# A change to a kernel

A Trainium2 kernel in raw Bass. Each change is traced through the code before it is run; then its result is given, and at the end why.

## The inputs

From the reference program:

~~~python
D_MODEL = 1024
BATCH = 1
SEQ = 256
DEPTH = 2
GRID_W = 64
CTX_LEN = 256
NORM_EPS = 1e-6
MLA_HEADS = 8
MLA_Q_RANK = 256
MLA_KV_RANK = 128
MLA_NOPE = 64
MLA_ROPE = 32
MLA_V = 64
MLA_WIDTH = MLA_HEADS * MLA_V
ROPE_BASE = 10000.0
Q_BLOCK = 128
POOL_WINDOWS = (2, 4, 8, 16)
POOL_WIDTH = 512
POOL_GROUP = POOL_WIDTH // len(POOL_WINDOWS)
GLA_HEADS = 4
GLA_DK = 64
GLA_DV = 128
GLA_KW = GLA_HEADS * GLA_DK
GLA_WIDTH = GLA_HEADS * GLA_DV
GLA_GATE_RANK = 16
GLA_TAU = 16.0
GLA_CHUNK = 64
N_BRANCH = 3
IN_NAMES = ('mla_q', 'mla_kv', 'mla_kr', 'mla_gate', 'pool_x', 'pool_gate',
            'gla_q', 'gla_k', 'gla_v', 'gla_af', 'gla_ab', 'gla_gate', 'merge')
IN_SIZES = (MLA_Q_RANK, MLA_KV_RANK, MLA_ROPE, MLA_WIDTH, POOL_WIDTH, POOL_WIDTH,
            GLA_KW, GLA_KW, GLA_WIDTH, GLA_GATE_RANK, GLA_GATE_RANK, GLA_WIDTH, N_BRANCH * D_MODEL)
D_IN = sum(IN_SIZES)
CHUNK = 64
N_LEFT_CHUNKS = 8
BAND = (N_LEFT_CHUNKS + 1) * CHUNK
HEAD_DIM = 64
def setup_inputs(seed=0):
    out = dict(first_inputs(seed))
    for name, value in second_inputs(seed + 1).items():
        if name != "x":
            out[name + "_2"] = value
    return out
def setup_inputs(seed=0):
    import zlib
    import numpy as np
    out = dict(_drawn_inputs(seed))
    spreads = {}
    factors = {'mla_q_norm': 8.0,
     'mla_kv_norm': 3.703,
     'gla_af_b': 3.636,
     'gla_ab_b': 3.651,
     'rg_b_a_2': 54.526,
     'rg_b_i_2': 27.386}
    for name, (base, spread) in spreads.items():
        noise = np.random.default_rng([zlib.crc32(name.encode()), seed]).standard_normal(out[name].shape)
        drawn = base * np.exp(spread * noise) if base else spread * noise
        out[name] = jnp.asarray(drawn.astype(out[name].dtype))
    for name, factor in factors.items():
        out[name] = (out[name] * factor).astype(out[name].dtype)
    return out
~~~

## The kernel

This version passes the check below. Parts that the changes do not touch are left out, as marked.

~~~python
import math
import concourse.bass as bass
from concourse import mybir
from contextlib import ExitStack
P = 128
D = 1024
KT = D // P
SEQ, CTX = 256, 256
TOK = CTX + SEQ
DEPTH = 2
QR, KVR = 256, 128
HEADS, NOPE, ROPE, VD = 8, 64, 32, 64
# ... lines 13 to 25 left out
def plan():
    at = 0
    for l in range(DEPTH):
        for name, n in (("mod", 12), ("win", 12), ("gv", 2), ("merge", 18), ("wout", 4)):
# ... lines 30 to 41 left out
    at = 0
# ... lines 43 to 58 left out
def stream():
    order, at = [], {}
    def group(name, plan, first, count):
        at[name] = len(order)
        order.extend(range(2 * plan + first, 2 * plan + first + count))
    group(("mod", 0), PLAN["mod", 0], 0, 16)
    for l in range(DEPTH):
        group(("win", l), PLAN["win", l], 0, 24)
# ... lines 67 to 70 left out
        group(("merge", l), PLAN["merge", l], 0, 36)
# ... lines 72 to 87 left out
STREAM, AT = stream()
BLOCK2 = AT["stick_qk"]
def slots():
    slot, nth, before, last, uses = [], [], [], {}, {}
# ... lines 92 to 102 left out
FILL = (0, 1, 2)
DOWN = (4, 5, 2, 3, 6, 7, 0, 1)
TAIL = 3
def program(nc, x_t, wstream, small, vecs, consts, rel, consts2, out_t):
# ... lines 107 to 113 left out
    with ExitStack() as ctx:
# ... lines 115 to 117 left out
        def sem(name):
            return ctx.enter_context(nc.semaphore(name))
# ... lines 120 to 124 left out
        at = 52 * KB_
# ... lines 126 to 202 left out
        RG = sb("RG", aA + 32 * KB_, KT, SEQ)
# ... lines 204 to 207 left out
        G = [ctx.enter_context(nc.psum_tensor(f"G{i}", [P, 512], f32)) for i in range(4)]
        S = [ctx.enter_context(nc.psum_tensor(f"S{i}", [P, 512], f32)) for i in range(2)]
        DB = [ctx.enter_context(nc.psum_tensor(f"D{i}", [P, 512], f32)) for i in range(2)]
        BANK = [*G, *S, *DB]
# ... lines 212 to 216 left out
        def hi_of(k):
            s = SLOT[k]
            return WH[:, s, :] if s < SLOTS else WHM[:, s - SLOTS, :]
# ... lines 220 to 249 left out
        hi_ready, lo_ready, halves_done = sem("hi_ready"), sem("lo_ready"), sem("halves_done")
# ... lines 251 to 254 left out
        g_ready, g_free = sem("g_ready"), sem("g_free")
        s_ready, s_free = sem("s_ready"), sem("s_free")
        d_ready, d_free = sem("d_ready"), sem("d_free")
# ... lines 258 to 262 left out
        turned, rowmax_ready, prob_ready, probn_ready, pt_ready, pv_done, av_free = (
            sem("turned"), sem("rowmax_ready"), sem("prob_ready"), sem("probn_ready"), sem("pt_ready"), sem("pv_done"), sem("av_free"))
# ... lines 265 to 289 left out
            def at(self, s):
                return self.n.get(s.name, 0)
# ... lines 292 to 302 left out
        def _(sp):
# ... lines 304 to 308 left out
            for k in range(SLOTS, HALVES):
                if BEFORE[k] is None:
                    sp.wait_ge(halves_done, AT["wout", 1] + 1)
                else:
                    sp.wait_ge(lo_ready, BEFORE[k] + 1)
# ... lines 314 to 319 left out
        def _(pool):
# ... lines 321 to 325 left out
            def sum_blocks(ready, blocks, ready_of):
                for b in range(4, blocks + 1, 2):
# ... lines 328 to 333 left out
            def post_sum(blocks):
                sum_blocks(msq_ready, blocks, lambda b: b)
# ... lines 336 to 343 left out
                    j = FB * i + f + 1
                    raw = HRAW[:, f % 3, :]
                    pool.wait_ge(hraw_ready, j)
                    p.tensor_copy(HH[:, f, :], raw).then_inc(hh_ready, 1)
                    pool.wait_ge(hh_ready, j)
                    p.tensor_tensor(HL[:, f, :], raw, HH[:, f, :].bitcast(f32), ALU.subtract).then_inc(hl_ready, 1)
            pool.dma_start(SW[:, :], small[0]).then_inc(small_in, 16)
            pool.wait_ge(layer_done, 1)
            pool.dma_start(SW[:, :], small[1]).then_inc(small_in, 16)
            pool.wait_ge(halves_done, AT["wout", 1] + 1)
            rel_q = rel.rearrange("p (h q) t -> p h q t", q=2)
            pool.dma_start(X[:, 0:6, CT], consts2).then_inc(bias_in, 16)
            pool.dma_start(BT[:, :, 0:P], rel_q[:, :, 0, 0:P]).then_inc(bias_in, 16)
            pool.dma_start(BT[:, :, P:TW], rel_q[:, :, 1, :]).then_inc(bias_in, 16)
            post_sum(6)
            pool.wait_ge(bias_in, 48)
            p.tensor_tensor(BT[:, :, 0:P], BT[:, :, 0:P], causal_neg[:, 0, 0:P].unsqueeze(1).to_broadcast([P, HEADS, P]), ALU.add)
            p.tensor_tensor(BT[:, :, P:TW], BT[:, :, P:TW], causal_neg[:, 1, :].unsqueeze(1).to_broadcast([P, HEADS, SEQ]),
                            ALU.add).then_inc(bt_ready, 1)
            pre_sum()
            post_sum(6)
            pre_sum()
            hidden(0)
            post_sum(4)
            pre_sum()
            for k in range(KT):
                pool.wait_ge(conv_hi, k + 1)
                p.tensor_tensor(CL[:, k, :], XC[:, k, :], CH[:, k, :].bitcast(f32), ALU.subtract).then_inc(conv_lo, 1)
            post_sum(6)
            pre_sum()
            hidden(1)
            post_sum(4)
        @block.tensor
        def _(pe):
            n = Count()
            blocks = Count()
            banks = Banks()
            mm = nc.tensor.matmul
            def product(out, pairs):
                for i, (w, x) in enumerate(pairs):
                    last = mm(out, w, x, start=i == 0, stop=i == len(pairs) - 1)
                return last
            def product3(out, k, terms):
                passes = [(w, a) for t, xh, xl in terms for w, a in ((hi_of(k), xh), (hi_of(k), xl), (lo_of(k), xh))
                          for w in [w[:, t * P:(t + 1) * P]]]
                return product(out, passes)
            def g_bank():
                b = blocks.next(g_free) - 1
                if b >= 4:
                    pe.wait_ge(g_free, b - 3)
                return G[b % 4]
            def d_bank():
                b = n.next(d_ready) - 1
                if b >= 2:
                    pe.wait_ge(d_free, b - 1)
                return DB[b % 2]
            def s_bank():
                b = n.next(s_ready) - 1
                if b >= 2:
                    pe.wait_ge(s_free, b - 1)
                return S[b % 2]
            def columns(k0, count, xh, xl, t, per_half=1, kts=KT):
                for i in range(count):
                    k = k0 + i
                    pe.wait_ge(lo_ready, k + 1)
                    for b in range(per_half):
                        last = product3(g_bank()[:, 0:t.stop - t.start], k,
                                        [(b * kts + j, xh[:, j, t], xl[:, j, t]) for j in range(kts)])
                    last.then_inc(halves_done, 1)
            def token_rows(k0, xh, xl, outs):
                for half in range(2):
                    k = k0 + half
                    pe.wait_ge(lo_ready, k + 1)
                    for rows_, bank in outs:
                        for j in range(4):
                            kt, cols = 4 * half + j, slice(j * 256, (j + 1) * 256)
                            for p, (x, w) in enumerate(((xh, hi_of(k)), (xl, hi_of(k)), (xh, lo_of(k)))):
# ... lines 421 to 426 stand in the diff
                    for i, k in enumerate(part):
                        if k % 2 == 0 or i == 0:
                            pe.wait_ge(sq_ready, n.next(sq_ready))
                        last = mm(bank[:, 0:t.stop - t.start], ones[:, 0:P], SQ[:, k, t], start=i == 0, stop=i == len(part) - 1)
                    last.then_inc(s_ready, 1)
            def transposes(src, count):
                bank = d_bank()
                for i in range(count):
                    last = nc.tensor.transpose(bank[:, i * P:(i + 1) * P], src[:, i * P:(i + 1) * P], ident)
                last.then_inc(d_ready, 1)
            def mod_half(k, i, bank, cr):
                pe.wait_ge(lo_ready, k + 1)
                for j in range(2):
                    kt = 2 * i + j
                    mm(bank[:, :], cr[:, kt, :], hi_of(k)[:, j * 512:(j + 1) * 512], start=kt == 0, stop=False)
                    last = mm(bank[:, :], cr[:, kt, :], lo_of(k)[:, j * 512:(j + 1) * 512], start=False, stop=kt == KT - 1)
                last.then_inc(halves_done, 1)
            def mod_turn(bank, col, row):
                for m in range(4):
                    last = mm(bank[:, 2 * (col + m):2 * (col + m) + 2], row[0:4, m * P:(m + 1) * P], SELT[0:4, :], start=True, stop=True)
                return last
            def mla_attention(l, units):
                first_qb, last = units[0][1], len(units) - 1
                pe.wait_ge(d_free, n.at(d_ready))
                k0 = AT["mod_rest"]
                def score(i):
                    h, qb, nk = units[i]
                    product(s_bank()[:, 0:nk], [(QB[0:QKD, h, qb * P:(qb + 1) * P], KB[0:QKD, h, 0:nk])]).then_inc(s_ready, 1)
                def turn(i):
                    pe.wait_ge(probn_ready, n.next(probn_ready))
                    for k in range(units[i][2] // P):
                        last_t = nc.tensor.transpose(DB[i % 2][:, k * P:(k + 1) * P], PR[:, i % 2, k * P:(k + 1) * P], ident)
                    last_t.then_inc(turned, 1)
                def weigh(i):
                    h, qb, nk = units[i]
                    if h % 2 == 0 and qb == first_qb:
                        pair = n.next(av_free) - 1
                        if pair >= 2:
                            pe.wait_ge(av_free, pair - 1)
                    bank = G[h // 2 % 2]
                    pe.wait_ge(pt_ready, n.next(pt_ready))
                    cols = slice((qb - first_qb) * P, (qb - first_qb + 1) * P)
                    b = VD * (h % 2)
                    product(bank[b:b + VD, cols], [(VM[:, k, h * VD:(h + 1) * VD], Z[:, Z_QLAT + i % 2, k * P:(k + 1) * P])
                                                   for k in range(nk // P)]).then_inc(pv_done, 1)
                def modulation(j):
                    if j % 4 == 0 and j:
                        pe.wait_ge(modrow_ready, 1 + j // 4)
                    mod_half(k0 + j, j % 4, G[2], CR1)
                def modulation_turn(c):
                    pe.wait_ge(modrow_ready, 1 + c + 1)
                    return mod_turn(G[3], 4 * c, MROW1[:, c % 2, :])
                for i in range(-2, len(units)):
                    if i + 2 <= last:
                        score(i + 2)
                    if 0 <= i + 1 <= last:
                        turn(i + 1)
                    if i >= 0:
                        weigh(i)
                    if l == 0 and i >= 0:
                        if i == 0:
                            pe.wait_ge(cl_ready, 2)
                        if i % 4 == 1 and i > 4:
                            modulation_turn(i // 4 - 1)
                        modulation(i)
                if l == 0:
                    modulation_turn(7).then_inc(sel_ready, 1)
            def first_block(l):
                t = AT_ if l == 0 else XT
                if l == 0:
                    pe.wait_ge(cl_ready, 1)
                    for c in range(4):
                        bank = g_bank()
                        for i in range(4):
                            mod_half(AT["mod", 0] + 4 * c + i, i, bank, CR0)
                    bank = g_bank()
                    pe.wait_ge(modrow_ready, 1)
                    for c in range(4):
# ... lines 505 to 510 stand in the diff
                for i in range(2):
                    token_rows(AT["gv", l] + 2 * i, XH, XL, [(slice(tb * P, (tb + 1) * P), g_bank()) for tb in range(4)])
                norm_sum([[0], [2, 3]], AT_)
                pe.wait_ge(lat_ready, n.next(lat_ready))
                pe.wait_ge(small_in, 16 * (l + 1))
                for h in range(HEADS):
                    product(d_bank()[0:QKD, 0:t.stop - t.start],
                            [(SW[:, SW_UQ + k * 768 + h * QKD:SW_UQ + k * 768 + (h + 1) * QKD], Z[:, Z_QLAT + k, t])
                             for k in range(2)]).then_inc(d_ready, 1)
                for h in range(HEADS):
                    product(d_bank()[0:NOPE, :], [(SW[:, SW_UK + h * NOPE:SW_UK + (h + 1) * NOPE], Z[:, Z_KV, :])]
                            ).then_inc(d_ready, 1)
                for tb in range(4):
                    product(d_bank()[:, :], [(Z[:, Z_KV, tb * P:(tb + 1) * P], SW[:, SW_UV:SW_UV + 512])]
                            ).then_inc(d_ready, 1)
                rot = C[KR:KR + ROPE, C_ROT:C_ROT + ROPE]
                product(d_bank()[KR:KR + ROPE, 0:SEQ], [(rot, Z[KR:KR + ROPE, Z_MISC, XT])]).then_inc(d_ready, 1)
                pe.wait_ge(qcopy_ready, n.next(qcopy_ready))
                for h in range(0, HEADS, 2):
                    product(d_bank()[KR:KR + ROPE, :].rearrange("p (h t) -> p h t", h=2),
                            [(rot, QB[KR:KR + ROPE, h:h + 2, XT])]).then_inc(d_ready, 1)
# ... lines 532 to 537 stand in the diff
                            ).then_inc(d_ready, 1)
                for d, row in ((0, AF), (1, AB)):
# ... lines 540 to 549 stand in the diff
                    for d in range(2):
                        c = order[d][step]
                        for j in range(2):
                            for e in range(2):
                                h = 2 * j + e
                                col = (2 * d + j) * P
                                last = mm(bank[e * GDK:(e + 1) * GDK, col:col + GDV],
                                          KDT[:, (2 * d + j) * NCH + c, e * GDK:(e + 1) * GDK],
                                          VG[:, c, h * GDV:(h + 1) * GDV], start=True, stop=True)
                    last.then_inc(d_ready, 1)
                pe.wait_ge(state_ready, n.next(state_ready))
                first = 0 if l == 0 else 2
                for j in range(2):
                    outs = [g_bank(), g_bank()]
                    for c in range(first, NCH):
                        cc = slice(c * GCH, (c + 1) * GCH)
                        for e in range(2):
                            r = slice(e * GDK, (e + 1) * GDK)
                            bank = d_bank()
                            for d in range(2):
                                last = mm(bank[:, d * P:(d + 1) * P], KTB[r, 2 * d + j, cc], QTB[r, 2 * d + j, cc], start=True, stop=True)
                            last.then_inc(d_ready, 1)
                        pe.wait_ge(gatt_ready, n.next(gatt_ready, 2))
                        for e in range(2):
                            r = slice(e * GDK, (e + 1) * GDK)
                            h = 2 * j + e
                            pairs = [(VG[:, c, h * GDV:(h + 1) * GDV], gatt(n.at(gatt_ready) // 2)[:, 2 * e + d, :]) for d in range(2)]
                            for d in range(2):
                                step = order[d].index(c) - 1
                                if step >= 0:
                                    pairs.append((ST[step][r, (2 * d + j) * P:(2 * d + j + 1) * P], QEB[r, 2 * d + j, cc]))
                            last = product(outs[e][:, (c - first) * GCH:(c - first + 1) * GCH], pairs)
                        last.then_inc(g_ready, 1)
                norm_sum([[0], [1], [2], [3]], t)
                pe.wait_ge(xn_ready, n.next(xn_ready))
                k0 = AT["merge", l]
                for b in range(3):
                    columns(k0 + 12 * b, 8, XH, XL, t)
                    pe.wait_ge(y_ready, n.next(y_ready))
                    columns(k0 + 12 * b + 8, 4, YH, YL, t, per_half=2, kts=4)
                pe.wait_ge(xn_ready, n.next(xn_ready))
                if l == 0:
                    columns(AT["wout", l], 8, XH, XL, t)
                    norm_sum([range(KT)], t)
            def take(b):
                if banks.take(b) > 1:
                    pe.wait_ge(bank_free[b], banks.n[b] - 1)
                return BANK[b]
            def column(k, bank, xh, xl, kts=range(KT)):
                pe.wait_ge(lo_ready, k + 1)
                last = product3(bank[:, 0:SEQ], k, [(kt, xh(kt), xl(kt)) for kt in kts])
                last.then_inc(halves_done, 1)
            def three_columns(k0, outs, xh, xl, kts, done):
                for h in range(3):
                    pe.wait_ge(lo_ready, k0 + h + 1)
                for i, kt in enumerate(kts):
                    yield kt
                    for h in range(3):
                        for p, (w, x) in enumerate(((hi_of(k0 + h), xh), (hi_of(k0 + h), xl), (lo_of(k0 + h), xh))):
                            last = mm(outs[h][:, 0:SEQ], w[:, kt * P:(kt + 1) * P], x(kt),
                                      start=i == 0 and p == 0, stop=i == KT - 1 and p == 2)
                        if i == KT - 1:
                            last.then_inc(halves_done, 1)
                done.append(1)
            def nh(kt):
                return XH2[:, kt, :]
            def nl(kt):
# ... lines 617 to 622 stand in the diff
                    column(k0 + i, take(banks.ring(ring)), nh, nl)
                bank = take(5)
                pe.wait_ge(acc_ready, n.next(acc_ready))
                mm(bank[:, 0:SEQ], ones[:, 0:P], PB_[:, :], start=True, stop=True).then_inc(sum_ready, 1)
            def post_sum_part(bank, first):
                pe.wait_ge(acc_ready, n.next(acc_ready))
                mm(bank[:, 0:SEQ], ones[:, 0:P], PB_[:, :], start=True, stop=False)
                for m in range(first, KT - 1):
                    pe.wait_ge(msq_ready, n.at(msq_ready) + m + 1)
                    mm(bank[:, 0:SEQ], ones[:, 0:P], SQ2[:, m, :], start=False, stop=False)
            def post_sum_end(bank):
                pe.wait_ge(msq_ready, n.next(msq_ready, KT))
                mm(bank[:, 0:SEQ], ones[:, 0:P], SQ2[:, KT - 1, :], start=False, stop=True).then_inc(sum_ready, 1)
            def last_column(k, bank, xh, xl):
                pe.wait_ge(lo_ready, k + 1)
                sums = None
                for kt in range(KT):
                    if kt == KT - 2:
                        sums = take(4)
                        post_sum_part(sums, 6)
                    for p, (w, x) in enumerate(((hi_of(k), xh), (hi_of(k), xl), (lo_of(k), xh))):
                        last = mm(bank[:, 0:SEQ], w[:, kt * P:(kt + 1) * P], x(kt), start=kt == 0 and p == 0, stop=kt == KT - 1 and p == 2)
                last.then_inc(halves_done, 1)
                post_sum_end(sums)
            def ffn(i):
                k0 = AT[f"gate_up{i}"]
                pre_normed(k0, RING)
                for h in range(4, 2 * FB):
                    column(k0 + h, take(banks.ring(RING)), nh, nl)
                k0 = AT[f"down{i}"]
                outs = {}
                for u in range(FB - TAIL):
                    pe.wait_ge(lo_ready, k0 + u + 1)
                    pe.wait_ge(hl_ready, FB * i + u + 1)
                    for m in range(KT):
                        if u == 0:
                            outs[m] = take(DOWN[m])
                        for p, (w, h) in enumerate(((hi_of(k0 + u), HH), (hi_of(k0 + u), HL), (lo_of(k0 + u), HH))):
                            last = mm(outs[m][:, 0:SEQ], w[:, m * P:(m + 1) * P], h[:, u, :], start=u == 0 and p == 0, stop=False)
                    last.then_inc(halves_done, 1)
                pe.wait_ge(hl_ready, FB * (i + 1))
                pe.wait_ge(lo_ready, k0 + FB)
                sums = None
                for m in range(KT):
                    if m == KT - 1:
                        sums = take(4)
                        post_sum_part(sums, 4)
                    for u in range(FB - TAIL, FB):
                        for p, (w, h) in enumerate(((hi_of(k0 + u), HH), (hi_of(k0 + u), HL), (lo_of(k0 + u), HH))):
                            last = mm(outs[m][:, 0:SEQ], w[:, m * P:(m + 1) * P], h[:, u, :], start=False, stop=u == FB - 1 and p == 2)
                        if m == KT - 1:
                            last.then_inc(halves_done, 1)
                    if m < KT - 1:
                        last.then_inc(down_ready, 1)
                post_sum_end(sums)
            def attention():
                k0 = AT["stick_qk"]
                pre_normed(k0, RING)
                done = {}
                def q_or_k(k, block, ring):
                    b = banks.ring(ring)
                    column(k, take(b), nh, nl)
                    done[block] = (b, banks.n[b])
                for j in range(4, 8):
                    q_or_k(k0 + j, 8 + j, RING)
                pe.wait_ge(r2_ready, n.next(r2_ready))
                bank = take(4)
                for tb in range(2):
                    last = nc.tensor.transpose(bank[:, tb * P:(tb + 1) * P], R2[:, tb * P:(tb + 1) * P], ident)
                last.then_inc(r2t_ready, 1)
                def v_rows(k, ring):
                    return [(slice(tb * P, (tb + 1) * P), take(banks.ring(ring))) for tb in range(2)]
                for i in range(2):
                    token_rows(AT["stick_v"] + 2 * i, XH2, XL2, v_rows(i, RING))
                def score(h, first, masked):
                    bank = take(4 + h % 2)
                    b, count = done[first + 4 + h // 2]
                    pe.wait_ge(bank_free[b], count)
                    r = slice(64 * (h % 2), 64 * (h % 2) + 64)
                    q, key = Z2[:, first + h // 2, :], Z2[:, first + 4 + h // 2, :]
                    if masked:
                        mm(bank[:, 0:TW], IDR[:, :], SNR[:, :], start=True, stop=False)
                    mm(bank[:, 0:P], q[r, 0:P], key[r, 0:P], start=not masked, stop=not masked)
                    mm(bank[:, P:TW], q[r, P:SEQ], key[r, :], start=not masked, stop=True).then_inc(score_ready, 1)
# ... lines 707 to 712 left out
                def weigh(h, v):
# ... lines 714 to 717 left out
                    mm(o[:, 0:SEQ], v[:, 0, h * 64:(h + 1) * 64], PT[:, h % 2, 0:SEQ], start=True, stop=False)
                    mm(o[:, P:SEQ], v[:, 1, h * 64:(h + 1) * 64], PT[:, h % 2, SEQ:TW], start=False, stop=True).then_inc(a_done, 1)
                def other_half():
                    for j in range(8):
                        q_or_k(AT["rel_qk"] + j, j, FILL)
                        yield
                    for i in range(2):
                        outs = v_rows(i, FILL)
                        for half in range(2):
                            k = AT["rel_v"] + 2 * i + half
                            pe.wait_ge(lo_ready, k + 1)
                            for rows_, bank in outs:
                                for j in range(4):
                                    kt, cols = 4 * half + j, slice(j * 256, (j + 1) * 256)
                                    for p, (x, w) in enumerate(((XH2, hi_of(k)), (XL2, hi_of(k)), (XH2, lo_of(k)))):
                                        last = mm(bank[:, 0:256], x[:, kt, rows_], w[:, cols],
                                                  start=kt == 0 and p == 0, stop=kt == KT - 1 and p == 2)
                            last.then_inc(halves_done, 1)
                            yield
                for b in (0, 1, 2, 3, 6, 7):
                    pe.wait_ge(bank_free[b], banks.n[b])
                fill = other_half()
                for i in range(-2, HEADS):
                    if i + 2 < HEADS:
                        score(i + 2, 8, True)
                    next(fill, None)
                    if 0 <= i + 1 < HEADS:
                        turn(i + 1)
                    if i % 4 == 2:
                        next(fill, None)
                    if i >= 0:
                        weigh(i, VS)
                for _ in fill:
                    pass
                for b in FILL:
                    pe.wait_ge(bank_free[b], banks.n[b])
                k0 = AT["attn_out"]
                outs = [take(b) for b in FILL]
                order_ = (4, 5, 6, 7, 0, 1, 2, 3)
                first3 = three_columns(k0, outs, lambda kt: AH[:, kt, :], lambda kt: AL[:, kt, :], order_, [])
                def out_part():
                    kt = next(first3, None)
                    if kt is not None:
                        pair = kt - 4 if kt >= 4 else kt + 4
                        pe.wait_ge(bank_free[3], rows_free + pair + 1)
                rows_free = banks.n[3] - 4
                for i in range(-2, HEADS):
                    if i + 2 < HEADS:
                        score(i + 2, 0, False)
                    if 0 <= i + 1 < HEADS:
                        turn(i + 1)
                    if i >= 4:
                        out_part()
                    if i >= 0:
                        weigh(i, VA)
                for _ in range(5):
                    out_part()
                for i in range(3, 7):
                    column(k0 + i, take((0, 1, 2, 6, 7)[i % 5]), lambda kt: AH[:, kt, :], lambda kt: AL[:, kt, :])
                last_column(k0 + 7, take(2), lambda kt: AH[:, kt, :], lambda kt: AL[:, kt, :])
            def recurrence():
                k0 = AT["rg_x"]
                pre_normed(k0, RING)
                for j in range(4, 8):
                    column(k0 + j, take(banks.ring(RING)), nh, nl)
                def gate(j):
                    k = AT["rg_gate"] + j if j < 2 else AT["rg_gate2"] + j - 2
                    column(k, take(banks.ring(RING)), nh, nl)
                def mixed(k, half):
                    pe.wait_ge(lo_ready, k + 1)
                    pe.wait_ge(conv_lo, 4 * half + 4)
                    for b in range(4):
                        kt = 4 * half + b // 2 * 2
                        last = product3(take(banks.ring(RING))[:, 0:SEQ], k,
                                        [(2 * b + j, CH[:, kt + j, :], CL[:, kt + j, :]) for j in range(2)])
                    last.then_inc(halves_done, 1)
                gate(0)
                gate(1)
                for i in range(4):
                    mixed(AT["rg_ai"] + i, i % 2)
                for j in range(2, KT):
# ... lines 799 to 804 stand in the diff
                    column(k0 + i, take(banks.ring(RING)), lambda kt: CH[:, kt, :], lambda kt: CL[:, kt, :])
                last_column(k0 + 7, take(banks.ring(RING)), lambda kt: CH[:, kt, :], lambda kt: CL[:, kt, :])
            pe.wait_ge(const_in, 32)
            for l in range(DEPTH):
                first_block(l)
            k0 = AT["wout", 1]
            for i in range(7):
                column(k0 + i, take(banks.ring(RING)), lambda kt: XH[:, kt, XT], lambda kt: XL[:, kt, XT])
            last_column(k0 + 7, take(banks.ring(RING)), lambda kt: XH[:, kt, XT], lambda kt: XL[:, kt, XT])
            attention()
            ffn(0)
            recurrence()
            ffn(1)
        @block.scalar
        def _(act):
            n = Count()
            blocks = Count()
            banks = Banks()
            split = Count()
            A = nc.scalar.activation
            def tables(name):
                nc.scalar.preload_act_table_set(name)
            def link(ins):
                ins.then_inc(act_step, 1)
                act.wait_ge(act_step, n.next(act_step))
            def s_bank():
                b = n.next(s_ready)
                act.wait_ge(s_ready, b)
                return S[(b - 1) % 2]
            def hi_upto(k):
                while split.at(hi_ready) <= min(k, HALVES - 1):
                    h = split.next(hi_ready) - 1
                    act.wait_ge(raw_in[SLOT[h]], 16 * NTH[h])
                    if BEFORE[h] is not None:
                        act.wait_ge(halves_done, BEFORE[h] + 1)
                    A(hi_of(h), raw_of(h), ACT.Copy).then_inc(hi_ready, 1)
            def rstd(width, t, out):
                bank = s_bank()
                w = t.stop - t.start
                A(out[:, 0:w], bank[:, 0:w], ACT.Ln, bias=EPS, scale=1.0 / width).then_inc(s_free, 1)
                act.wait_ge(s_free, n.next(s_free))
                A(out[:, 0:w], out[:, 0:w], ACT.Exp, scale=-0.5).then_inc(rstd_ready, 1)
            def square(src, t):
                for k in range(0, KT, 2):
                    A(SQ[:, k:k + 2, t], src[:, k:k + 2, t], ACT.Square).then_inc(sq_ready, 1)
            def steps(k0, count, evacuate=None):
                for i in range(count):
                    hi_upto(k0 + i + SLOTS)
                    if evacuate:
                        act.wait_ge(halves_done, k0 + i + 1)
                        evacuate(i)
            def copies(k0, count, buf, src_w, dst, off=0, func=ACT.Copy):
                base_ = blocks.at(g_free)
                def evacuate(i):
                    A(buf[:, i + off, dst], G[(base_ + i) % 4][:, 0:src_w], func).then_inc(g_free, 1)
                steps(k0, count, evacuate)
                blocks.next(g_free, count)
            def upper(dst, src, t, pairs=4):
                for p in range(pairs):
                    act.wait_ge(xraw_ready, n.next(xraw_ready))
                    A(dst[:, 2 * p:2 * p + 2, t], src[:, 2 * p:2 * p + 2, t], ACT.Copy).then_inc(xh_ready, 1)
            def mla_softmax(l, units):
                def exponentials(i):
                    nk = units[i][2]
                    b = n.next(s_ready)
                    n.next(s_free)
                    act.wait_ge(s_ready, b)
                    act.wait_ge(rowmax_ready, n.next(rowmax_ready))
                    A(PR[:, i % 2, 0:nk], S[(b - 1) % 2][:, 0:nk], ACT.Exp, bias=STAT[:, i % 2, 0:1],
                      accum_out=STAT[:, i % 2, 1:2]).then_inc(prob_ready, 1)
                def keys_on_partitions(i):
                    nk = units[i][2]
                    act.wait_ge(turned, n.next(turned))
                    if i >= 2:
                        act.wait_ge(pv_done, n.at(pv_done) - 1)
                    A(Z[:, Z_QLAT + i % 2, 0:nk], DB[i % 2][:, 0:nk], ACT.Copy).then_inc(pt_ready, 1)
                    n.next(pv_done)
# ... lines 882 to 900 left out
            def first_block(l):
                t = AT_ if l == 0 else XT
                if l == 0:
                    blocks.next(g_free, 5)
# ... lines 905 to 911 left out
                p0 = AT["win", l]
# ... lines 913 to 916 left out
                act.wait_ge(g_free, blocks.at(g_free))
                steps(AT["gv", l], 4)
                blocks.next(g_free, 8)
# ... lines 920 to 929 left out
                if l == 0:
                    hi_upto(AT["merge", 0] + SLOTS - 1)
# ... lines 932 to 943 left out
                blocks.next(g_free, 4)
# ... lines 945 to 955 left out
                k0 = AT["merge", l]
                for b in range(3):
# ... lines 958 to 960 left out
                    base_ = blocks.at(g_free)
                    def sigmoid(i):
                        A(SG[:, i, t], G[(base_ + i) % 4][:, 0:t.stop - t.start], ACT.Sigmoid).then_inc(g_free, 1)
                    steps(k0 + 12 * b, 8, sigmoid)
                    steps(k0 + 12 * b + 8, 4)
                    blocks.next(g_free, 16)
# ... lines 967 to 969 left out
                if l == 0:
                    copies(AT["wout", l], 8, XN, t.stop - t.start, t)
                    act.wait_ge(g_free, blocks.at(g_free))
# ... lines 973 to 1029 left out
            def attention():
# ... lines 1031 to 1056 left out
                def weights(h, count):
                    act.wait_ge(bank_free[4 + h % 2], count)
# ... lines 1059 to 1068 left out
                def pair(p, block_):
                    take(3)
                    act.wait_ge(a_done, n.at(a_done) + 2 * p + 2)
                    A(AH[:, block_, :], G[3][:, 0:SEQ], ACT.Copy).then_inc(ah_ready, 1)
# ... lines 1073 to 1097 left out
                for _ in fill:
# ... lines 1099 to 1131 left out
            def recurrence():
# ... lines 1133 to 1165 left out
                b, count = sigmoids(k0 + 1, 1, RG, "ba")
# ... lines 1167 to 1169 left out
                act.wait_ge(bank_free[b], count)
# ... lines 1171 to 1188 left out
                b, count = gate_free[3]
                act.wait_ge(bank_free[b], count)
# ... lines 1191 to 1193 left out
                b, count = gate_free[7]
                act.wait_ge(bank_free[b], count)
# ... lines 1196 to 1211 left out
        def _(dve):
            n = Count()
            blocks = Count()
# ... lines 1215 to 1220 left out
            def d_bank():
                b = n.next(d_ready)
                dve.wait_ge(d_ready, b)
                return DB[(b - 1) % 2]
# ... lines 1225 to 1228 left out
            def g_next():
                return G[(blocks.next(g_free) - 1) % 4]
# ... lines 1231 to 1237 left out
            def lo_upto(k):
                while split.at(lo_ready) <= min(k, HALVES - 1):
                    h = split.next(lo_ready) - 1
                    dve.wait_ge(hi_ready, h + 1)
                    v.tensor_tensor(lo_of(h), raw_of(h), hi_of(h).bitcast(f32), ALU.subtract).then_inc(lo_ready, 1)
            def steps(k0, count):
                lo_upto(k0 + count - 1 + SLOTS)
# ... lines 1245 to 1266 left out
            def mla_units_(l, units):
# ... lines 1268 to 1282 left out
                def out_of_bank(i):
                    if i >= 0:
                        n.next(pv_done)
                        h, qb, _ = units[i]
                        if h % 2 == 1 and qb == last_qb:
                            dve.wait_ge(pv_done, n.at(pv_done))
                            j = h // 2
                            v.tensor_tensor(ZG[:, j, t], G[j % 2][:, 0:t.stop - t.start], ZG[:, j, t], ALU.mult).then_inc(av_free, 1)
                def mod_rows(c):
                    dve.wait_ge(halves_done, k0 + 4 * c + 4)
                    v.tensor_copy(MROW1[0:4, c % 2, :], G[2][0:4, :]).then_inc(modrow_ready, 1)
# ... lines 1294 to 1330 left out
            def first_block(l):
                t = AT_ if l == 0 else XT
                w = t.stop - t.start
                if l == 0:
                    p0 = AT["mod", 0]
                    for c in range(4):
# ... lines 1337 to 1339 left out
                        if c < 3:
                            last.then_inc(g_free, 1)
                    last.then_inc(modrow_ready, 1)
                    dve.wait_ge(modrow_ready, 1)
                    dve.sem_inc(g_free, 1)
                    wait(g_ready)
                    b0 = VEC["mod_b"]
                    v.tensor_tensor(MOD[:, 0:2 * KT, :], g_next()[:, 0:4 * KT].rearrange("p (a b) -> p a b", b=2),
                                    V[:, b0:b0 + 4 * KT].rearrange("p (a b) -> p a b", b=2), ALU.add).then_inc(g_free, 1)
                    dve.wait_ge(g_free, blocks.at(g_free))
# ... lines 1350 to 1365 left out
                steps(AT["win", l], 24)
                blocks.next(g_free, 24)
                dve.wait_ge(g_free, blocks.at(g_free))
                for i in range(2):
# ... lines 1370 to 1372 left out
                    for tb in range(4):
                        v.tensor_copy(VG[:, tb, 256 * i:256 * (i + 1)], g_next()[:, 0:256]).then_inc(g_free, 1)
# ... lines 1375 to 1386 left out
                for h in range(HEADS):
                    v.tensor_scalar(QB[0:QKD, h, t], d_bank()[0:QKD, 0:w], float(QKD) ** -0.5, None, ALU.mult).then_inc(d_free, 1)
                dve.wait_ge(d_free, n.at(d_ready))
                dve.sem_inc(qcopy_ready, 1)
                for h in range(HEADS):
                    v.tensor_copy(KB[0:NOPE, h, :], d_bank()[0:NOPE, :]).then_inc(d_free, 1)
                for tb in range(4):
                    v.tensor_copy(VM[:, tb, :], d_bank()[:, :]).then_inc(d_free, 1)
# ... lines 1395 to 1397 left out
                v.tensor_tensor(tmp[:, 0, :], d_bank()[r, 0:SEQ], sin, ALU.mult).then_inc(d_free, 1)
# ... lines 1399 to 1401 left out
                for h in range(0, HEADS, 2):
                    q = QB[r, h:h + 2, XT]
                    v.tensor_tensor(tmp, d_bank()[r, :].rearrange("p (h t) -> p h t", h=2),
                                    sin.unsqueeze(1).to_broadcast([ROPE, 2, SEQ]), ALU.mult).then_inc(d_free, 1)
# ... lines 1406 to 1411 left out
                if l == 0:
                    lo_upto(AT["merge", 0] + SLOTS - 1)
                    wait(sel_ready)
                    b0 = VEC["mod_b"] + 4 * KT
                    link(v.tensor_tensor(MOD[:, 2 * KT:, :], G[3][:, 0:8 * KT].rearrange("p (a b) -> p a b", b=2),
# ... lines 1417 to 1421 left out
                for s in segs(l):
# ... lines 1423 to 1429 left out
                    for g, win in enumerate(WINDOWS):
                        after, before = PADW + win // 2, PADW - win // 2
# ... lines 1432 to 1437 left out
                    for g, win in enumerate(WINDOWS):
                        last = v.scalar_tensor_tensor(out=PB[:, g, s], in0=PB[:, g, s], scalar=1.0 / win,
# ... lines 1440 to 1443 left out
                for g in range(4):
                    gate = ZG[:, 4 + g, t]
                    v.scalar_tensor_tensor(out=gate, in0=d_bank()[:, 0:w], scalar=vec("pscale", 4 * l + g), in1=gate,
                                           op0=ALU.mult, op1=ALU.mult).then_inc(d_free, 1)
                for i in range(4):
                    last = v.tensor_scalar(LG[:, i, :], d_bank()[:, :], vec("gab", 4 * l + i), None, ALU.add)
                    last.then_inc(d_free, 1)
                dve.wait_ge(d_free, n.at(d_ready))
# ... lines 1452 to 1480 left out
                for i in range(4):
                    v.tensor_copy(KDT[:, i * NCH:(i + 1) * NCH, :], d_bank()[:, :].rearrange("p (a b) -> p a b", b=P)).then_inc(d_free, 1)
                dve.wait_ge(d_free, n.at(d_ready))
                dve.sem_inc(kdt_ready, 1)
                for step in range(3):
# ... lines 1486 to 1497 left out
                    last.then_inc(d_free, 1)
                    dve.wait_ge(d_free, n.at(d_ready))
# ... lines 1500 to 1502 left out
                for j in range(2):
                    for c in range(first, NCH):
                        i = n.next(gatt_ready, 2) // 2
                        for e in range(2):
# ... lines 1507 to 1511 left out
                            dve.sem_inc(d_free, 1)
                    wait(g_ready, NCH - first)
                    for e in range(2):
                        last = v.tensor_copy(OG[:, 2 * j + e, t], g_next()[:, 0:w])
                        last.then_inc(g_free, 1)
                dve.wait_ge(g_free, blocks.at(g_free))
# ... lines 1518 to 1527 left out
                k0 = AT["merge", l]
                for b in range(3):
                    lower(YH, YL, ZG[:, 4 * b:4 * b + 4, :], t, 2, done=y_ready, announce=True)
                    blocks.next(g_free, 8)
                    steps(k0 + 12 * b, 8)
                    dve.wait_ge(g_free, blocks.at(g_free))
                    for half in range(4):
                        lo_upto(k0 + 12 * b + 8 + half + SLOTS)
                        dve.wait_ge(halves_done, k0 + 12 * b + 8 + half + 1)
                        for i in (2 * half, 2 * half + 1):
                            v.tensor_tensor((SG if b else MG)[:, i, t], g_next()[:, 0:w], SG[:, i, t], ALU.mult).then_inc(g_free, 1)
                    dve.wait_ge(g_free, blocks.at(g_free))
# ... lines 1540 to 1546 left out
                if l == 0:
                    steps(AT["wout", l], 8)
                    blocks.next(g_free, 8)
# ... lines 1550 to 1610 left out
            def attention():
# ... lines 1612 to 1636 left out
                def lower_pair(block_):
                    take(3)
                    wait(ah_ready)
                    v.tensor_tensor(AL[:, block_, :], G[3][:, 0:SEQ], AH[:, block_, :].bitcast(f32), ALU.subtract).then_inc(bank_free[3], 1)
# ... lines 1641 to 1662 left out
                for _ in fill:
# ... lines 1664 to 1696 left out
            def recurrence():
# ... lines 1698 to 1736 left out
                for half, r in enumerate(halves_):
                    b, count = ig_free[2 + half]
                    dve.wait_ge(bank_free[b], count)
# ... lines 1740 to 1782 left out
def constants():
# ... lines 1784 to 1798 left out
    for g, w in enumerate(WINDOWS):
        for e, ts in enumerate((np.arange(PADW), np.arange(SEQ - PADW, SEQ))):
            count = np.minimum(ts + w // 2, SEQ) - np.maximum(ts - w // 2, 0)
            at = C_EDGE + (2 * g + e) * PADW
            c[:, at:at + PADW] = w / count
# ... lines 1804 to 1808 left out
def kernel(**inputs):
# ... lines 1810 to 1822 left out
    names = ("q", "kv", "kr", "mg", "px", "pg", "gq", "gk", "gv", "af", "ab", "gg", "merge")
    small = np.zeros((DEPTH, P, NSW), np.float32)
    for l in range(DEPTH):
        w = {n: a["w_in"][l][:, ends[i]:ends[i + 1]] for i, n in enumerate(names)}
        pad = np.zeros((D, 16), np.float32)
        win = np.concatenate([w["kv"], w["af"], pad, w["ab"], pad, w["kr"], pad, pad, w["gk"], w["gq"], w["q"],
                              w["px"], w["mg"], w["pg"], w["gg"]], axis=1)
        put(PLAN["mod", l], a["mod_w"][l].reshape(2, 4, P, 6, 512).transpose(3, 0, 2, 1, 4).reshape(12, P, -1))
        put(PLAN["win", l], cols(win))
        put(PLAN["gv", l], rows(w["gv"]))
        for b, branch in enumerate(("w_branch_mla", "w_branch_pool", "w_branch_gla")):
            put(PLAN["merge", l] + 6 * b, cols(w["merge"][:, b * D:(b + 1) * D]))
            put(PLAN["merge", l] + 6 * b + 4, cols(a[branch][l], 4))
# ... lines 1836 to 1856 left out
    def column(name, x, at=0):
        x = x.reshape(-1, P).T
        vecs[:, VEC[name] + at:VEC[name] + at + x.shape[1]] = x
    both = np.stack([a["c_ctx"], a["c"][0]])
# ... lines 1861 to 1887 left out
~~~

## The check

Each version is built for the chip and then run in the instruction-level simulator with its race detector on. The run must end, and the outputs must be finite and agree with the reference within bounds. A version can fail by a data race, a semaphore race, a deadlock, NaN or inf, wrong values, a read of memory that it has not written, or a refusal by the build. The simulator fills memory that was never written with NaN and refuses most reads of bytes that still belong to an earlier tile.

## Change 1, to the kernel above

~~~diff
--- before.py
+++ after.py
@@ -421,6 +421,13 @@
                                 last = mm(bank[:, 0:256], x[:, kt, rows_], w[:, cols],
                                           start=kt == 0 and p == 0, stop=kt == KT - 1 and p == 2)
                     last.then_inc(halves_done, 1)
+            def warm(k, count):
+                b = blocks.at(g_free)
+                pe.wait_ge(lo_ready, k + 1)
+                if b >= 4:
+                    pe.wait_ge(g_free, b - 3)
+                for _ in range(count):
+                    mm(G[b % 4][:, 0:2 * P], hi_of(k)[:, 0:P], hi_of(k)[:, 0:2 * P], start=True, stop=True)
             def norm_sum(parts, t):
                 for part in parts:
                     bank = s_bank()
@@ -505,6 +512,7 @@
                         last = mod_turn(bank, 4 * c, MROW[:, c * 512:(c + 1) * 512])
                     last.then_inc(g_ready, 1)
                 norm_sum([range(KT)], AT_)
+                warm(AT["win", l], 110)
                 pe.wait_ge(xn_ready, n.next(xn_ready))
                 columns(AT["win", l], 8, XH, XL, AT_)
                 columns(AT["win", l] + 8, 16, XH, XL, t)
@@ -532,6 +540,8 @@
                 pe.wait_ge(qkv_ready, n.next(qkv_ready))
                 pe.wait_ge(kr_copied, n.next(kr_copied))
                 mla_attention(l, mla_units(l))
+                if l == 0:
+                    warm(AT["merge", l], 100)
                 pe.wait_ge(pooled_ready, n.next(pooled_ready))
                 for g in range(4):
                     product(d_bank()[:, 0:t.stop - t.start], [(SW[:, SW_PW + g * P:SW_PW + (g + 1) * P], PB[:, g, t])]
@@ -540,10 +550,14 @@
                     for j in range(2):
                         product(d_bank()[:, :], [(SW[row:row + 16, SW_DW + j * P:SW_DW + (j + 1) * P], Z[row:row + 16, Z_MISC, :])]
                                 ).then_inc(d_ready, 1)
+                warm(AT["merge", l], 170)
                 for d in range(2):
+                    if d:
+                        warm(AT["merge", l], 20)
                     pe.wait_ge(decayed, n.next(decayed))
                     for j in range(2):
                         transposes(KDB[:, 2 * d + j, :], NCH)
+                warm(AT["merge", l], 60)
                 pe.wait_ge(kdt_ready, n.next(kdt_ready))
                 for step in range(3):
                     bank = d_bank()
@@ -617,6 +631,9 @@
                 return XL2[:, kt, :]
             def pre_normed(k0, ring, after=4):
                 outs = [take(banks.ring(ring)) for _ in range(3)]
+                pe.wait_ge(lo_ready, k0 + 1)
+                for _ in range(35):
+                    mm(outs[0][:, 0:SEQ], hi_of(k0)[:, 0:P], hi_of(k0)[:, 0:SEQ], start=True, stop=True)
                 for kt in three_columns(k0, outs, nh, nl, range(KT), []):
                     pe.wait_ge(nl_ready, n.next(nl_ready))
                 for i in range(3, after):
@@ -799,6 +816,9 @@
                     gate(j)
                 k0 = AT["rg_out"]
                 outs = [take(banks.ring(RING)) for _ in range(3)]
+                pe.wait_ge(lo_ready, k0 + 1)
+                for _ in range(110):
+                    mm(outs[0][:, 0:SEQ], hi_of(k0)[:, 0:P], hi_of(k0)[:, 0:SEQ], start=True, stop=True)
                 for kt in three_columns(k0, outs, lambda kt: CH[:, kt, :], lambda kt: CL[:, kt, :], range(KT), []):
                     pe.wait_ge(y_lo, 1 + kt // 4)
                 for i in range(3, 7):
~~~

### Trace

1. The diff by hunk.
 - `warm(k, count)`: a PE helper. It reads the block count, waits on `lo_ready` and `g_free`, and issues `count` matmuls into `G[b % 4][:, 0:256]` from `hi_of(k)`. It increments nothing.
 - `warm(AT["win", l], 110)` before the `xn_ready` wait, for both layers.
 - `warm(AT["merge", l], 100)` after `mla_attention`, layer 0 only.
 - `warm(AT["merge", l], …)` with 170, 20 and 60 around the `decayed` and `kdt_ready` waits.
 - `pre_normed`: 35 matmuls into `outs[0][:, 0:SEQ]`, after a wait on `lo_ready`.
 - `recurrence`: 110 matmuls into `outs[0]` before the `rg_out` columns.

2. Operand legality. `hi_of(k)` is a [128, 1024] half. It serves already as stationary (`w[:, t * P:(t + 1) * P]`) and as moving operand (`hi_of(k)[:, j * 512:(j + 1) * 512]` in `mod_half`). The new use is a 128-column stationary and a 256-column moving operand, so both sides have K = 128. The output is 256 fp32 = 1024 bytes, inside one 2 KiB bank. The names `blocks`, `G`, `lo_ready` and `hi_of` exist in that scope, and `Count.at` is printed. This is legal.

3. Does the junk leak into results? Each dummy has `start=True, stop=True`. The next real user of that bank opens with `start=i == 0` or `start=i == 0 and p == 0` over the same columns. The Trainium skill's PSUM page says that the first-matmul flag clears the bank's written bits and overwrites. In `warm`, the next `g_bank()` returns index b, the same bank, and its first product starts afresh. In gla, `outs[e]` is written in 128-column slices, each by its own `product` with a start, and DVE reads only the written width. No junk is read.

4. Bank choice against `g_bank`. `g_bank` takes index b and waits `g_free >= b - 3`; `warm` computes the same b without counting it and waits for the same value. For layer 0, 4 + 1 banks give b = 5, so G[1], with a wait for 2. The second bank (c = 1) was copied by DVE with `last.then_inc(g_free, 1)`, and PE has passed `modrow_ready` 1 as well. For layer 1: 5 + 24 + 8 + 4 + 48 + 8 = 97, again G[1], with a wait for 94, which is the evacuation of index 93 in `copies(AT["wout", l], 8, …)`. The counted users of G[1] are covered.

5. Could the extra wait on `g_free` be met by different increments? Its value is exactly the one that the following `g_bank` waits for. Increments up to it come from one engine at a time, with hand-over waits such as `dve.wait_ge(g_free, blocks.at(g_free))` between. No new value is introduced.

6. Lifetime of `hi_of(k)`. `lo_ready >= k + 1` follows DVE's read of the half, which waited `hi_ready >= h + 1`. ACT rewrites the slot only after `halves_done >= BEFORE[h] + 1`, which counts k's own columns, issued after the dummies. MATMULs complete in program order per the TensorE page, so the dummies have finished by then.

7. Can the early `lo_ready` waits deadlock?
 - `win`: after `norm_sum`, DVE needs nothing further from PE to reach `steps(AT["win", l], 24)`, by which win's first half is split at the latest. Closed for what is printed.
 - `merge`, layer 0: DVE runs `lo_upto(AT["merge", 0] + SLOTS - 1)` before `wait(sel_ready)`. The halves that this frees on are the last of those from `AT["mod_rest"]` on, done inside `mla_attention`. ACT has the matching `hi_upto`.
 - `merge`, layer 1: ACT's `steps(AT["gv", l], 4)` reaches gv + 3 + SLOTS, past merge's first half if merge follows gv. DVE's win steps reach gv - 1 + SLOTS, and its gv loop has three left-out lines. SLOTS is not printed, so nothing printed shows DVE stopping short.

8. Uncounted users of G[1]. `weigh` writes `G[h // 2 % 2]`, so heads 2, 3, 6 and 7 use G[1], released by `av_free`, not `g_free`. At the warm calls after attention b = 5 + 24 + 8 = 37 in layer 0, so G[1]; in layer 1, 97 + 32 = 129, G[1] too. Can a dummy overwrite heads 6 and 7 before DVE's `v.tensor_tensor(ZG[:, j, t], G[j % 2]…)` for j = 3?

9. Layer 1 first. Its earliest warm there is the 170, after eight `d_bank()` products that wait `d_free` one release behind. Those releases come from DVE's pooled gate writes and `LG` writes, printed after the attention part of its stream. VectorE is strict FIFO, and each of these instructions increments upon completion. PE therefore arrives after the pair's multiply.

10. Layer 0, the 100 dummies. PE has just run `modulation_turn(7)`, which waits `modrow_ready >= 9`: 1 from the first block plus eight `mod_rows`. `mod_rows(7)` waits `halves_done >= k0 + 32`, reached after `modulation(31)`, which PE issues after `weigh(31)`. So PE waits for DVE's very last modulation copy. If `out_of_bank(31)` precedes `mod_rows(7)` in DVE's stream, the read of G[1] is behind PE's wait. If it follows, the 100 dummies race with it. The calling loop of these two functions is left out. `lo_ready` does not settle it, since merge's first half can be split once a slot of the halves from `AT["mod_rest"]` on frees. No printed line shows the bad order.

11. G[3], written by `modulation_turn(7)` and read by DVE for `MOD`, and G[2] are not touched, since b % 4 = 1. During the 20 and the 60, DVE and PE use DB, separate banks, so no bank conflict there.

12. `pre_normed`. `take` waits `bank_free[b] >= banks.n[b] - 1` for a reused bank. Before, the first write also followed `nl_ready`; now it comes earlier. Is a bank there ever a first take? Before the first `pre_normed`, `wout` 1 made eight ring takes; with eight banks in all, a ring cycles by then, so `outs[0]` is a reuse and waits for its release. The `lo_ready` wait of k0 + 1 is the first that `three_columns` makes anyway, before `nl_ready`.

13. `recurrence`. `outs[0]` is likewise taken before the dummies, and `three_columns` would wait on the same half before `y_lo`. The dummies read only weights, so moving ahead of `y_lo` exposes nothing.

14. Weighing. No certain fault appears. The riskiest access is the layer 0 write to G[1] straight after attention; the line that guards it is `pe.wait_ge(modrow_ready, 1 + c + 1)` at c = 7, given that DVE takes its last pair out before its last modulation copy. A data race there is the main alternative, a layer 1 `lo_ready` deadlock the lesser. The forecast is a pass, with that reservation.

Verdict before the run: it passes the check (chance of passing: 69 in 100).

### Result

The version failed with a data race.

~~~text
PsumBankConflict: PSUM bank conflict (core 0): PE WRITE(G1) and the earlier DVE READ(G1) both use PSUM bank 1, partitions 0-31, and nothing orders them: the earlier instruction is DVE instruction #280 and engine PE is only synchronized with DVE instructions through #279.
Prior Instruction I-15897 : DVE TensorTensor wait:S[pv_done]>=32 out=[dt.float32@ZG_75_set+1536:[[6144, 128], [1, 512]]] in=[dt.float32@G1_set:[[512, 128], [1, 512]], dt.float32@ZG_75_set+1536:[[6144, 128], [1, 512]]] op=AluOpType.mult  update:S[av_free]++1
Current Instruction I-2839 :  PE Matmult wait:S[g_free]>=34 out=[dt.float32@G1_set:[[512, 128], [1, 256]]] in=[dt.float32r@WH_50_set+1024:[[3072, 128], [1, 256]], dt.float32r@WH_50_set+1024:[[3072, 128], [1, 128]]] start_tensor_calc=True stop_tensor_calc=True tile_size=(128, 128) tile_position=(0, 0) 
~~~

## Trying a fix

Step 10's second order is the fault: DVE #280 is `out_of_bank(31)`'s read of G1 (`pv_done` 32), PE is synchronized through #279 only, and the 100 dummies wait `g_free` 34, which is 37 - 3. PE must first wait for `av_free` 4, the layer 0 pair count.

~~~diff
--- before.py
+++ after.py
@@ -542,4 +542,5 @@
                 mla_attention(l, mla_units(l))
                 if l == 0:
+                    pe.wait_ge(av_free, n.at(av_free))
                     warm(AT["merge", l], 100)
                 pe.wait_ge(pooled_ready, n.next(pooled_ready))
~~~

`weigh` counts four pairs, so the new wait asks for 4, which the named multiply supplies on completion. That multiply needs `pv_done` 32, already issued by PE, so no cycle arises. Layer 1's increments follow its own products, after this wait. Later warm calls in layer 0 come behind it; those in layer 1 come behind `d_free` releases. What remains is a hidden second fault, such as a `lo_ready` deadlock at a warm call or a conflict resting on left-out lines. Chance of passing: 85 in 100.

The patched version passed the check.

The run confirms that the wait for `av_free` 4 orders layer 0's dummies after the last pair's multiply; the patched version was not run on a chip. The patch cures the fault and keeps every dummy. It gives up the overlap of the first 100 dummies with that multiply. Layer 1's 170 dummies still rest on the `d_free` waits of step 9.

## Why change 1 failed

A PE write and a DVE read of one PSUM bank in the same 32-partition quadrant need an order. A wait on another semaphore gives it only if the increment that it waits for is ordered after the read; the release counted by `g_free` 34 and the copy counted by `modrow_ready` 9 are not. Before the change, the `decayed`, `kdt_ready` and `state_ready` waits stood before the next write to that bank.

A run on the chip could go wrong too (not run): the Trainium skill's PSUM page says such an overlap raises `PSUM_COLLISION` and corrupts reads, and the dummies can also overwrite heads 6 and 7.

The trace in hindsight. Step 8 asked the right question and step 10 closed it wrongly. It reasoned from `pe.wait_ge(modrow_ready, 1 + c + 1)` and concluded "No printed line shows the bad order". That turns the test round: a race needs only that no line proves the good order. Step 14 then took as given that DVE empties its last pair before its last modulation copy.

The loop that orders these two DVE calls is left out, so the printed code left the gap open. In layer 0 `pe.wait_ge(av_free, pair - 1)` reaches only 2, at pair 3, while the last pair's multiply raises the count to 4.

Step 4's "counted users" did not cover attention's use. The counts 37, 97 and 129 stand. The layer 1 deadlock suspected in step 7 has its `lo_ready` waits unchanged in the patched version, which passes.

To carry over. When a matmul into a shared PSUM bank is added or moved earlier, list every user of that bank under every semaphore and find the PE wait that covers each one's last read. A wait on `g_free` covers a read released on another semaphore, such as `av_free`, only where the `g_free` increment that it waits for is ordered after that read.
